# Reordering of the query projection around the sliding-window key preparation in the even mixer, and scheduling priority of the odd mixer's input norm

A Trainium2 kernel in Tile, reviewed for correctness before it was run.

## The reference

~~~python
import math
import jax, jax.numpy as jnp
from jax import lax
import numpy as np
D_MODEL = 2048
BATCH = 1
SEQ = 256
DEPTH = 2
HEAD_DIM = 64
BLOCK = 128
EPS = 1e-6
H_A = D_MODEL // (2 * HEAD_DIM)
Q_LORA = D_MODEL // 4
KV_LORA = D_MODEL // 8
IDX_HEADS = 16
IDX_DIM = 64
TOPK_MAX = 256
TOPK_DIV = 4
H_B = D_MODEL // (2 * HEAD_DIM)
KV_B = H_B // 8
WINDOW = 128
H_C = D_MODEL // HEAD_DIM
N_BUCKETS = 32
MAX_DISTANCE = 1024
D_FF = 128 * (-(-(8 * D_MODEL // 3) // 128))
CONV_WIDTH = 3
PLE_DIM = 256
W_IN_EVEN = Q_LORA + KV_LORA + IDX_DIM + IDX_HEADS + H_B * HEAD_DIM + 2 * KV_B * HEAD_DIM
W_IN_ODD = 3 * H_C * HEAD_DIM + H_C
N_EVEN = (DEPTH + 1) // 2
N_ODD = DEPTH // 2
kernel_name = "hybrid_dsa_swa_fox_convffn_trunk"
def rms_norm(x, g):
    xf = x.astype(jnp.float32)
    y = xf * lax.rsqrt(jnp.mean(xf * xf, axis=-1, keepdims=True) + EPS)
    return y.astype(x.dtype) * g
def rel_bucket(dist):
    n = jnp.maximum(dist, 0)
    exact = N_BUCKETS // 2
    nf = jnp.maximum(n, 1).astype(jnp.float32)
    large = exact + (jnp.log(nf / exact) / math.log(MAX_DISTANCE / exact)
                     * (N_BUCKETS - exact)).astype(jnp.int32)
    large = jnp.minimum(large, N_BUCKETS - 1)
    return jnp.where(n < exact, n, large)
def to_blocks(t):
    b, s = t.shape[:2]
    return jnp.moveaxis(t.reshape((b, s // BLOCK, BLOCK) + t.shape[2:]), 1, 0)
def from_blocks(o):
    nb, b, q, f = o.shape
    return jnp.moveaxis(o, 0, 1).reshape(b, nb * q, f)
def dsa_attention(c_q, c_kv, k_idx, w_idx, cq_g, ckv_g, w_uq, q_g, w_qidx, w_uv, bias_tab):
    B, S, _ = c_q.shape
    nb = S // BLOCK
    topk = min(TOPK_MAX, S // TOPK_DIV)
    cq = rms_norm(c_q, cq_g)
    kv = rms_norm(c_kv, ckv_g)
    q = rms_norm((cq @ w_uq).reshape(B, S, H_A, KV_LORA), q_g)
    q_idx = (cq @ w_qidx).reshape(B, S, IDX_HEADS, IDX_DIM)
    idx_scale = (IDX_DIM * IDX_HEADS) ** -0.5
    att_scale = KV_LORA ** -0.5
    pos = jnp.arange(S)
    def block(args):
        n, q_b, qi_b, wi_b = args
        t = n * BLOCK + jnp.arange(BLOCK)
        dots = jax.nn.relu(jnp.einsum('bqhd,bsd->bqhs', qi_b, k_idx))
        score = jnp.einsum('bqh,bqhs->bqs', wi_b, dots).astype(jnp.float32) * idx_scale
        score = jnp.where(pos[None, None, :] <= t[None, :, None], score, -jnp.inf)
        _, sel = lax.top_k(score, topk)
        kv_sel = jax.vmap(lambda kvb, ib: kvb[ib])(kv, sel)
        dist = t[None, :, None] - sel
        bias = jnp.moveaxis(bias_tab[rel_bucket(dist)], 3, 1)
        logits = (jnp.einsum('bqhc,bqkc->bhqk', q_b, kv_sel).astype(jnp.float32) * att_scale
                  + bias.astype(jnp.float32))
        logits = jnp.where((dist >= 0)[:, None], logits, -jnp.inf)
        probs = jax.nn.softmax(logits, axis=-1).astype(kv.dtype)
        o_lat = jnp.einsum('bhqk,bqkc->bqhc', probs, kv_sel)
        o = jnp.einsum('bqhc,hcd->bqhd', o_lat, w_uv)
        return o.reshape(B, BLOCK, H_A * HEAD_DIM)
    out = lax.map(block, (jnp.arange(nb), to_blocks(q), to_blocks(q_idx), to_blocks(w_idx)))
    return from_blocks(out)
def swa_sink_attention(q, k, v, q_g, k_g, sinks, bias_tab):
    B, S, _ = q.shape
    nb = S // BLOCK
    G = H_B // KV_B
    q = rms_norm(q.reshape(B, S, H_B, HEAD_DIM), q_g).reshape(B, nb, BLOCK, KV_B, G, HEAD_DIM)
    k = rms_norm(k.reshape(B, S, KV_B, HEAD_DIM), k_g)
    v = v.reshape(B, S, KV_B, HEAD_DIM)
    def band(t):
        tb = jnp.pad(t, ((0, 0), (BLOCK, 0), (0, 0), (0, 0))).reshape(B, nb + 1, BLOCK, KV_B, HEAD_DIM)
        return jnp.concatenate([tb[:, :-1], tb[:, 1:]], axis=2)
    kb, vb = band(k), band(v)
    i = jnp.arange(BLOCK)[:, None]
    j = jnp.arange(2 * BLOCK)[None, :]
    dist = i + BLOCK - j
    key_pos = jnp.arange(nb)[:, None, None] * BLOCK - BLOCK + j[None]
    mask = (dist >= 0) & (dist < WINDOW) & (key_pos >= 0)
    bias = jnp.moveaxis(bias_tab[rel_bucket(dist)], -1, 0).reshape(KV_B, G, BLOCK, 2 * BLOCK)
    logits = (jnp.einsum('bnqhgd,bnkhd->bnhgqk', q, kb).astype(jnp.float32) * HEAD_DIM ** -0.5
              + bias.astype(jnp.float32))
    logits = jnp.where(mask[None, :, None, None], logits, -jnp.inf)
    sink = jnp.broadcast_to(sinks.reshape(KV_B, G, 1, 1).astype(jnp.float32), logits.shape[:-1] + (1,))
    probs = jax.nn.softmax(jnp.concatenate([logits, sink], axis=-1), axis=-1)[..., :-1].astype(v.dtype)
    o = jnp.einsum('bnhgqk,bnkhd->bnqhgd', probs, vb)
    return o.reshape(B, S, H_B * HEAD_DIM)
def forgetting_attention(proj, f_bias, q_g, k_g):
    B, S, _ = proj.shape
    nb = S // BLOCK
    HD = H_C * HEAD_DIM
    q, k, v, f = jnp.split(proj, [HD, 2 * HD, 3 * HD], axis=-1)
    q = rms_norm(q.reshape(B, S, H_C, HEAD_DIM), q_g)
    k = rms_norm(k.reshape(B, S, H_C, HEAD_DIM), k_g)
    v = v.reshape(B, S, H_C, HEAD_DIM)
    log_f = jax.nn.log_sigmoid((f + f_bias).astype(jnp.float32))
    cum = jnp.cumsum(log_f, axis=1)
    cum_k = jnp.moveaxis(cum, 2, 1)
    pos = jnp.arange(S)
    scale = HEAD_DIM ** -0.5
    def block(args):
        n, q_b, c_b = args
        t = n * BLOCK + jnp.arange(BLOCK)
        decay = jnp.moveaxis(c_b, 2, 1)[..., None] - cum_k[:, :, None, :]
        logits = jnp.einsum('bqhd,bshd->bhqs', q_b, k).astype(jnp.float32) * scale + decay
        logits = jnp.where(pos[None, :] <= t[:, None], logits, -jnp.inf)
        probs = jax.nn.softmax(logits, axis=-1).astype(v.dtype)
        return jnp.einsum('bhqs,bshd->bqhd', probs, v).reshape(B, BLOCK, HD)
    out = lax.map(block, (jnp.arange(nb), to_blocks(q), to_blocks(cum)))
    return from_blocks(out)
def conv_ffn(h, w_up, conv_w, w_down):
    u = h @ w_up
    C = u.shape[-1]
    u = lax.conv_general_dilated(u, conv_w[:, None, :], window_strides=(1,),
                                 padding=[(CONV_WIDTH - 1, 0)],
                                 dimension_numbers=('NWC', 'WIO', 'NWC'),
                                 feature_group_count=C)
    gate, up = jnp.split(u, 2, axis=-1)
    return (jax.nn.silu(gate) * up) @ w_down
def setup_inputs(seed: int = 0) -> dict:
    key = jax.random.key(seed)
    ks = iter(jax.random.split(key, 40))
    f32 = jnp.float32
    D = D_MODEL
    def w(shape, fan_in):
        return jax.random.normal(next(ks), shape, f32) * fan_in ** -0.5
    def gain(shape):
        return 1.0 + 0.02 * jax.random.normal(next(ks), shape, f32)
    def normal(shape, s):
        return s * jax.random.normal(next(ks), shape, f32)
    return {
        "x": jax.random.normal(next(ks), (BATCH, SEQ, D), f32),
        "p": jax.random.normal(next(ks), (DEPTH, BATCH, SEQ, PLE_DIM), f32),
        "attn_norm": gain((DEPTH, D)),
        "ffn_norm": gain((DEPTH, D)),
        "ple_norm": gain((DEPTH, D)),
        "rel_bias": normal((N_BUCKETS, H_A + H_B), 0.3),
        "w_in_even": w((N_EVEN, D, W_IN_EVEN), D),
        "a_cq_norm": gain((N_EVEN, Q_LORA)),
        "a_ckv_norm": gain((N_EVEN, KV_LORA)),
        "a_w_uq": w((N_EVEN, Q_LORA, H_A * KV_LORA), Q_LORA),
        "a_q_norm": gain((N_EVEN, KV_LORA)),
        "a_w_qidx": w((N_EVEN, Q_LORA, IDX_HEADS * IDX_DIM), Q_LORA),
        "a_w_uv": w((N_EVEN, H_A, KV_LORA, HEAD_DIM), KV_LORA),
        "b_q_norm": gain((N_EVEN, HEAD_DIM)),
        "b_k_norm": gain((N_EVEN, HEAD_DIM)),
        "b_sinks": normal((N_EVEN, H_B), 1.0),
        "w_out_even": w((N_EVEN, D, D), D),
        "w_in_odd": w((N_ODD, D, W_IN_ODD), D),
        "c_forget_bias": 2.5 + normal((N_ODD, H_C), 1.0),
        "c_q_norm": gain((N_ODD, HEAD_DIM)),
        "c_k_norm": gain((N_ODD, HEAD_DIM)),
        "w_out_odd": w((N_ODD, D, D), D),
        "w_up": w((DEPTH, D, 2 * D_FF), D),
        "ffn_conv": w((DEPTH, CONV_WIDTH, 2 * D_FF), CONV_WIDTH),
        "w_down": w((DEPTH, D_FF, D), D_FF),
        "w_ple_gate": w((DEPTH, D, D), D),
        "w_ple_proj": w((DEPTH, PLE_DIM, D), PLE_DIM),
    }
def reference(x, p, attn_norm, ffn_norm, ple_norm, rel_bias, w_in_even, a_cq_norm, a_ckv_norm,
              a_w_uq, a_q_norm, a_w_qidx, a_w_uv, b_q_norm, b_k_norm, b_sinks, w_out_even,
              w_in_odd, c_forget_bias, c_q_norm, c_k_norm, w_out_odd, w_up, ffn_conv, w_down,
              w_ple_gate, w_ple_proj):
    bias_a = rel_bias[:, :H_A]
    bias_b = rel_bias[:, H_A:]
    o1 = Q_LORA
    o2 = o1 + KV_LORA
    o3 = o2 + IDX_DIM
    o4 = o3 + IDX_HEADS
    o5 = o4 + H_B * HEAD_DIM
    o6 = o5 + KV_B * HEAD_DIM
    for i in range(DEPTH):
        h = rms_norm(x, attn_norm[i])
        if i % 2 == 0:
            e = i // 2
            proj = h @ w_in_even[e]
            c_q, c_kv, k_idx, w_idx, qb, kb, vb = jnp.split(proj, [o1, o2, o3, o4, o5, o6], axis=-1)
            y_a = dsa_attention(c_q, c_kv, k_idx, w_idx, a_cq_norm[e], a_ckv_norm[e], a_w_uq[e],
                                a_q_norm[e], a_w_qidx[e], a_w_uv[e], bias_a)
            y_b = swa_sink_attention(qb, kb, vb, b_q_norm[e], b_k_norm[e], b_sinks[e], bias_b)
            y = jnp.concatenate([y_a, y_b], axis=-1) @ w_out_even[e]
        else:
            o = i // 2
            y = forgetting_attention(h @ w_in_odd[o], c_forget_bias[o], c_q_norm[o], c_k_norm[o]) @ w_out_odd[o]
        x = x + y
        x = x + conv_ffn(rms_norm(x, ffn_norm[i]), w_up[i], ffn_conv[i], w_down[i])
        gate = jax.nn.sigmoid(rms_norm(x, ple_norm[i]) @ w_ple_gate[i])
        x = x + gate * (p[i] @ w_ple_proj[i])
    return x
_drawn_inputs = setup_inputs
def setup_inputs(seed=0):
    import zlib
    import numpy as np
    out = dict(_drawn_inputs(seed))
    spreads = {}
    factors = {'ffn_norm': 3.075,
     'ple_norm': 200.0,
     'a_cq_norm': 3.537,
     'a_ckv_norm': 8.0,
     'a_q_norm': 8.0,
     'b_q_norm': 8.0,
     'b_k_norm': 8.0,
     'b_sinks': 142.38,
     'c_q_norm': 28.377,
     'c_k_norm': 29.17,
     'c_forget_bias': 5.779}
    for name, (base, spread) in spreads.items():
        noise = np.random.default_rng([zlib.crc32(name.encode()), seed]).standard_normal(out[name].shape)
        drawn = base * np.exp(spread * noise) if base else spread * noise
        out[name] = __import__('jax').numpy.asarray(drawn.astype(out[name].dtype))
    for name, factor in factors.items():
        out[name] = (out[name] * factor).astype(out[name].dtype)
    return out
~~~

## The kernel before

This version passed the check below.

Parts that the change does not touch are left out, as marked.

~~~python
import itertools
from contextlib import ExitStack
import concourse.bass as bass
import concourse.tile as tile
from concourse import mybir
from concourse._compat import with_exitstack
from concourse.masks import make_identity
F32 = mybir.dt.float32
F32R = mybir.dt.float32r
I32 = mybir.dt.int32
AF = mybir.ActivationFunctionType
ALU = mybir.AluOpType
AX = mybir.AxisListType
P = 128
S = 256
NT = S // P
D = 2048
KD = D // P
HD = 64
EPS = 1e-6
H_A = 16
H_B = 16
H_C = 32
Q_LORA = 512
KV_LORA = 256
IDX_H = 16
TOPK = 64
D_FF = 5504
NFB = D_FF // P
PLE = 256
NB = 32
RV = 384
NEG = -1e30
MAXNEG = -3.0e38
CAUSAL = -1.0e37
PR = 300
CWB = 96
ATW = 528
HR = 6
UP_BANKS = ("mm", "qk")
MAGIC = float(0x5F3759DF)
BANKS = dict(mm=3, o=1, qk=2, ax=2)
@with_exitstack
def trunk(ctx, tc, t, onehot, out):
    nc = tc.nc
    PSUM = bass.MemoryType.PSUM
    const = ctx.enter_context(tc.tile_pool(name="const", bufs=1))
    wp = ctx.enter_context(tc.tile_pool(name="wp", bufs=3))
    gp = ctx.enter_context(tc.tile_pool(name="gp", bufs=1))
    sm = ctx.enter_context(tc.tile_pool(name="sm", bufs=3))
    work = ctx.enter_context(tc.tile_pool(name="work", bufs=2))
    pp = ctx.enter_context(tc.tile_pool(name="pp", bufs=1, space=PSUM))
    dram = ctx.enter_context(tc.tile_pool(name="dram", bufs=1, space=bass.MemoryType.DRAM))
    ident = const.tile([P, P], F32, name="ident")
    make_identity(nc, ident)
    def bcast_rows(ap1d, n):
        return bass.AP(tensor=ap1d.tensor, offset=ap1d.offset, ap=[[0, P], [1, n]])
    def psum(tag="ax"):
        return pp.tile([P, 512], F32, tag=tag, name="ps_" + tag, bufs=BANKS[tag])
    def rsqrt(dst, src, n, scale, post=1.0):
        v, y, a = (sm.tile([P, NT, 8], F32, tag="rq_" + c, name="rq_" + c)[:, :, :n] for c in "vya")
# ... lines 62 to 73 left out
    xt = [const.tile([P, NT, 512], F32, name=f"x{j}") for j in range(4)]
# ... lines 75 to 82 left out
    def load(src, k0, nk, c0, ncols):
        n = nk * ncols
        raw = wp.tile([P, 2048], F32, tag="raw", name="raw", bufs=3)
# ... lines 86 to 88 left out
    def granule(src, k0, nk, c0, ncols):
        key = (src.tensor.name, src.offset, k0, nk, c0, ncols)
        v = ahead.pop(key) if key in ahead else load(src, k0, nk, c0, ncols)
        his, los = [], []
        hk = max(1, nk // 2)
        for z in range(0, nk, hk):
            m = min(hk, nk - z)
            hi = wp.tile([P, 1024], F32R, tag="whi", name="whi", bufs=5)[:, :m * ncols].rearrange("p (k c) -> p k c", k=m)
            lo = wp.tile([P, 1024], F32R, tag="wlo", name="wlo", bufs=5)[:, :m * ncols].rearrange("p (k c) -> p k c", k=m)
# ... lines 98 to 130 left out
    def make_ht(name):
        h = HT()
        h.t = [gp.tile([P, 4, 2, S], F32R, tag=f"ht{j}", name=f"{name}{j}") for j in range(4)]
# ... lines 134 to 143 left out
    def load_gain(gain, j):
        g = gp.tile([P, 512], F32, tag="gbc", name="gain", bufs=2)
        nc.sync.dma_start(g, bcast_rows(gain[j * 512:(j + 1) * 512], 512))
        return g
    def norm(gain, name, loaded=()):
        h = make_ht(name)
        rstd = sm.tile([P, NT], F32, tag="rstd", name="rstd")
        h.rstd = [rstd[:, b:b + 1] for b in range(NT)]
        accs = sm.tile([P, NT, 4], F32, tag="ssx", name="ssx")
        for j in range(4):
            g = loaded[j] if j < len(loaded) else load_gain(gain, j)
            for b in range(NT):
                xg = work.tile([P, 512], F32, tag="xg", name="xg")
                nc.vector.tensor_tensor(xg, xs[b][j], g, op=ALU.mult)
                transpose_split(h, j, b, xg)
                junk = work.tile([P, 512], F32, tag="junk", name="junk")
                nc.scalar.activation(junk, xs[b][j], AF.Square, accum_out=accs[:, b, j:j + 1])
        tot = sm.tile([P, NT], F32, tag="sst", name="sst")
# ... lines 162 to 192 left out
    def attention(pool, heads, b, qk, logits, vv, y_out, halves, extra=0, mask=None):
# ... lines 194 to 197 left out
        nl = sm.tile([P, 8], F32, tag="att_l", name="att_l", bufs=2)[:, :nh]
        rl = sm.tile([P, 8], F32, tag="att_r", name="att_r", bufs=2)[:, :nh]
        def front(grps):
            per = len(grps[0])
            pss = [psum("qk") for _ in grps]
            ss = [pool.tile([P, ATW], F32, tag="att_s", name="att_s", bufs=4)[:, :per * (n + extra)]
# ... lines 204 to 208 left out
            for grp, ps, s in zip(grps, pss, ss):
# ... lines 210 to 213 left out
                nm = sm.tile([P, 4], F32, tag="att_m", name="att_m", bufs=4)[:, :per]
# ... lines 215 to 224 left out
        def back(grps, ss):
            per = len(grps[0])
            pTs = []
            for s in ss:
# ... lines 229 to 233 left out
                pT = pool.tile([P, 512], F32, tag="att_p", name="att_p", bufs=2)
# ... lines 235 to 261 left out
    def ssq_heads(pool, ps, nh, dst):
        sq = work.tile([P, 512], F32, tag="junk", name="junk")
        nc.scalar.activation(sq[:, :nh * HD], ps, AF.Square)
        nc.vector.tensor_reduce(dst, sq[:, :nh * HD].rearrange("p (h d) -> p h d", h=nh), axis=AX.X, op=ALU.add)
    def heads_rstd(ssq, n, rx, width, post=1.0):
        r = sm.tile([P, NT, 8], F32, tag="hr", name="hr", bufs=HR)[:, :, :n]
        tmp = sm.tile([P, NT, 8], F32, tag="hrt", name="hrt")[:, :, :n]
# ... lines 269 to 274 left out
    def even_mixer(i, e):
        W = t["w_in_even"][e]
        with ExitStack() as es:
            ev = es.enter_context(tc.tile_pool(name="ev", bufs=1))
            def bias_tile(h0, nh):
                tl = ev.tile([P, 1024], F32, tag="toe", name="toe", bufs=2).rearrange("p (h c) -> p h c", h=nh)
                src = bass.AP(tensor=rvd.tensor, offset=rvd.offset + h0 * RV, ap=[[1, P], [RV, nh], [1, S]])
                nc.sync.dma_start(tl, src)
                return tl
            def key_bias(toe, m, n):
                v = toe[:, m, :n]
                return bass.AP(tensor=v.tensor, offset=v.offset + n - 1, ap=[v.ap[0], [-1, n]])
            gains = []
            for j in range(4):
                if j < 2:
                    gains.append(load_gain(t["attn_norm"][i], j))
                load_x(j)
                if j < 2:
                    key = (W.tensor.name, W.offset, 2 * j, 2, 0, Q_LORA)
                    ahead[key] = load(W, 2 * j, 2, 0, Q_LORA)
            h = norm(t["attn_norm"][i], "n0", gains)
            rx = h.rstd
            gq = gp.tile([P, 512], F32, tag="gbc", name="gq", bufs=2)
            nc.sync.dma_start(gq, bcast_rows(t["a_cq_norm"][e], Q_LORA))
            gkv = gp.tile([P, 512], F32, tag="gbc", name="gkv", bufs=2)[:, :KV_LORA]
            nc.sync.dma_start(gkv, bcast_rows(t["a_ckv_norm"][e], KV_LORA))
            cq = HT()
            cq.hi = ev.tile([P, 4, S], F32R, name="cq_hi")
            cq.lo = ev.tile([P, 4, S], F32R, name="cq_lo")
            ps = moving(W, 0, Q_LORA, h.lhs, KD, 2)
            ss = sm.tile([P, NT, 1], F32, tag="ssq", name="ssq")
            cs = []
            for b in range(NT):
                c = work.tile([P, 512], F32, tag="xg", name="xg")
                cs.append(c)
                nc.scalar.copy(c, ps[b])
                junk = work.tile([P, 512], F32, tag="junk", name="junk")
                nc.scalar.activation(junk, c, AF.Square, accum_out=ss[:, b])
            r = heads_rstd(ss, 1, rx, Q_LORA)
            for b in range(NT):
                c = cs[b]
                nc.vector.scalar_tensor_tensor(c, c, r[:, b], gq, op0=ALU.mult, op1=ALU.mult)
                pt = psum()
                for k in range(4):
                    nc.tensor.transpose(pt[:, k * P:(k + 1) * P], c[:, k * P:(k + 1) * P], ident)
                split_evict(cq.hi[:, :, b * P:(b + 1) * P], cq.lo[:, :, b * P:(b + 1) * P],
                            pt.rearrange("p (a c) -> p a c", a=4))
            cq_lhs = lambda k, b: (cq.hi[:, k, b * P:(b + 1) * P], cq.lo[:, k, b * P:(b + 1) * P])
            ot = ev.tile([P, 1024], F32, tag="toe", name="oh", bufs=2)[:NB + 1]
            oh = ot[:, :2 * RV].rearrange("p (a m) -> p a m", a=2)
            tab = ot[:, 2 * RV:2 * RV + H_A + H_B]
            nc.vector.memset(tab, NEG)
            nc.sync.dma_start(tab[:NB], t["rel_bias"])
            nc.sync.dma_start(oh, onehot)
            rvd = dram.tile([H_A + H_B, RV], F32, name="rvd")
            for m in range(2):
                pr = psum()
                nc.tensor.matmul(pr[:16, :RV], tab[:, m * 16:(m + 1) * 16], oh[:, m, :], start=True, stop=True)
                rv = ev.tile([P, ATW], F32, tag="att_s", name="rv", bufs=4)[:16, :RV]
                nc.scalar.copy(rv, pr[:16, :RV])
                nc.gpsimd.dma_start(rvd[m * 16:(m + 1) * 16, :], rv)
            qg_col = ev.tile([P, 16], F32, name="qg_col")[:, :2]
            nc.sync.dma_start(qg_col, t["a_q_norm"][e].rearrange("(k p) -> p k", p=P))
            kvT = ev.tile([P, 2, S], F32, name="kvT")
            kvgT = ev.tile([P, 2, S], F32, name="kvgT")
            kiT = ev.tile([P, S], F32, name="kiT")
            wix = [ev.tile([P, IDX_H], F32, name=f"wix{b}") for b in range(NT)]
            o1 = Q_LORA
            n2 = KV_LORA + HD + IDX_H
            ps = moving(W, o1, n2, h.lhs, KD)
            ss = sm.tile([P, NT, 1], F32, tag="ssq", name="ssq")
            raws = []
            for b in range(NT):
                raw = work.tile([P, 512], F32, tag="y", name="rawkv")
                raws.append(raw)
                nc.scalar.copy(raw[:, :n2], ps[b])
                junk = work.tile([P, 512], F32, tag="junk", name="junk")
                nc.scalar.activation(junk[:, :KV_LORA], raw[:, :KV_LORA], AF.Square, accum_out=ss[:, b])
            r = heads_rstd(ss, 1, rx, KV_LORA)
            for b in range(NT):
                raw = raws[b]
                kv = work.tile([P, 512], F32, tag="xg", name="xg")
                nc.vector.scalar_tensor_tensor(kv[:, :KV_LORA], raw[:, :KV_LORA], r[:, b], gkv, op0=ALU.mult, op1=ALU.mult)
                nc.vector.tensor_scalar(kv[:, KV_LORA:KV_LORA + P].rearrange("p (a d) -> p a d", a=2),
                                        raw[:, None, KV_LORA:KV_LORA + HD].to_broadcast([P, 2, HD]),
                                        rx[b], None, op0=ALU.mult)
                nc.vector.tensor_scalar(wix[b], raw[:, KV_LORA + HD:n2], rx[b], (HD * IDX_H) ** -0.5,
                                        op0=ALU.mult, op1=ALU.mult)
                pt = psum()
                for k in range(3):
                    nc.tensor.transpose(pt[:, k * P:(k + 1) * P], kv[:, k * P:(k + 1) * P], ident)
                nc.vector.tensor_copy(kvT[:, :, b * P:(b + 1) * P], pt[:, :2 * P].rearrange("p (a c) -> p a c", a=2))
                for k in range(2):
                    nc.scalar.activation(kvgT[:, k, b * P:(b + 1) * P], pt[:, k * P:(k + 1) * P], AF.Copy,
                                         scale=qg_col[:, k:k + 1])
                nc.vector.tensor_copy(kiT[:, b * P:(b + 1) * P], pt[:, 2 * P:3 * P])
            Wqi = t["a_w_qidx"][e]
            qiT = [ev.tile([P, 4, S], F32, tag="qT", name="qiT", bufs=6) for _ in range(2)]
            for c in range(2):
                hi, lo = granule(Wqi, 0, 4, c * 512, 512)
                for f in range(0, 4, 2):
                    pq = psum()
                    for ff in range(2):
                        cols = slice((f + ff) * P, (f + ff + 1) * P)
                        for k in range(4):
                            for m, (l, r) in enumerate(((hi, cq.hi), (hi, cq.lo), (lo, cq.hi))):
                                nc.tensor.matmul(pq[:, ff * S:(ff + 1) * S], l[k][:, cols], r[:, k, :],
                                                 start=k == 0 and m == 0, stop=k == 3 and m == 2)
                    nc.scalar.copy(qiT[c][:, f:f + 2, :], pq.rearrange("p (a c) -> p a c", a=2))
            h_qa = {}
            def proj_a(c):
                qT = []
                rqs = sm.tile([P, NT, 4], F32, tag="rqa", name="rqa", bufs=4)
                sqs = sm.tile([P, NT, 4], F32, tag="sqa", name="sqa")
                for cc in range(2):
                    ps = moving(t["a_w_uq"][e], (c * 2 + cc) * 512, 512, cq_lhs, 4)
                    qTc = ev.tile([P, 4, S], F32, tag="qT", name="qaT", bufs=6)
                    qT.append(qTc)
                    for b in range(NT):
                        qr = work.tile([P, 512], F32, tag="xg", name="xg")
                        nc.scalar.copy(qr, ps[b])
                        for z in range(2):
                            junk = work.tile([P, 512], F32, tag="junk", name="junk")
                            nc.scalar.activation(junk[:, :256], qr[:, z * 256:(z + 1) * 256], AF.Square,
                                                 accum_out=sqs[:, b, cc * 2 + z:cc * 2 + z + 1])
                        transpose_to(qTc[:, :, b * P:(b + 1) * P], qr, 4)
                rsqrt(rqs, sqs, 4, 1.0 / KV_LORA, post=KV_LORA ** -0.5)
                h_qa[c] = qT, rqs
            proj_a(0)
            sel = []
            with tc.high_priority(offset=PR):
                for b in range(NT):
                    n = P * (b + 1)
                    acc = ev.tile([P, S], F32, name=f"score{b}")
                    nc.gpsimd.memset(acc[:, :n], 0.0)
                    nc.gpsimd.affine_select(acc[:, b * P:n], acc[:, b * P:n], pattern=[[-1, P]], compare_op=ALU.is_ge,
                                            fill=CAUSAL, base=0, channel_multiplier=1)
                    for grps in head_groups(IDX_H, n, True):
                        pds = [psum("qk") for _ in grps]
                        for g, m, hh in alternate(grps):
                            q0 = (hh % 2) * HD
                            nc.tensor.matmul(pds[g][:, m * n:(m + 1) * n], qiT[hh // 8][q0:q0 + HD, (hh % 8) // 2, b * P:(b + 1) * P],
                                             kiT[q0:q0 + HD, :n], start=True, stop=True)
                        for grp, pd in zip(grps, pds):
                            rl = ev.tile([P, ATW], F32, tag="att_s", name="relu", bufs=4)[:, :512]
                            nc.scalar.activation(rl, pd, AF.Relu)
                            for m, hh in enumerate(grp):
                                nc.vector.scalar_tensor_tensor(acc[:, :n], rl[:, m * n:(m + 1) * n],
                                                               wix[b][:, hh:hh + 1], acc[:, :n],
                                                               op0=ALU.mult, op1=ALU.add)
                    m8 = ev.tile([P, 16], F32, tag="m8", name="m8", bufs=2)[:, :8]
                    for _ in range(TOPK // 8):
                        nc.vector.max(m8, acc[:, :n])
                        nc.vector.match_replace(acc[:, :n], m8, acc[:, :n], MAXNEG)
                    nc.vector.tensor_scalar(acc[:, :n], acc[:, :n], MAXNEG, -NEG, op0=ALU.is_equal, op1=ALU.mult)
                    nc.vector.tensor_scalar(acc[:, :n], acc[:, :n], NEG, None, op0=ALU.add)
                    sel.append(acc)
            o5 = Q_LORA + KV_LORA + HD + IDX_H + H_B * HD
            ps = moving(W, o5, 4 * HD, h.lhs, KD)
            bg = ev.tile([P, 16], F32, name="bg")[:, :2]
            for m, nm in enumerate(("b_q_norm", "b_k_norm")):
                for z in range(2):
                    nc.sync.dma_start(bg[z * HD:(z + 1) * HD, m:m + 1], t[nm][e].rearrange("(d o) -> d o", o=1))
            nc.vector.tensor_tensor(bg[:, 0:1], bg[:, 0:1], bg[:, 1:2], op=ALU.mult)
            kbT = ev.tile([P, 2, S], F32, name="kbT")
            vB = ev.tile([P, NT, 2 * HD], F32, name="vB")
            sk = sm.tile([P, NT, 2], F32, tag="sk", name="sk")
            kks = []
            for b in range(NT):
                kk = work.tile([P, 512], F32, tag="xg", name="xg")
                kks.append(kk)
                nc.scalar.copy(kk[:, 2 * P:3 * P], ps[b][:, :P])
                nc.scalar.activation(vB[:, b, :], ps[b][:, P:], AF.Copy, scale=rx[b])
                ssq_heads(ev, kk[:, 2 * P:3 * P], 2, sk[:, b])
            rk = heads_rstd(sk, 2, rx, HD)
            for b in range(NT):
                kk = kks[b]
                for g in range(2):
                    nc.vector.tensor_scalar(kk[:, g * P:(g + 1) * P].rearrange("p (a d) -> p a d", a=2),
                                            kk[:, None, 2 * P + g * HD:2 * P + (g + 1) * HD].to_broadcast([P, 2, HD]),
                                            rk[:, b, g:g + 1], None, op0=ALU.mult)
                transpose_to(kbT[:, :, b * P:(b + 1) * P], kk, 2, scale=bg[:, 0:1])
            proj_a(1)
            vA = ev.tile([P, NT, H_A * HD], F32, name="vA")
            for c in range(2):
                wuv = ev.tile([P, 1024], F32, tag="toe", name="wuv", bufs=2)
                wuv = wuv.rearrange("p (k h d) -> p k h d", k=2, h=8)
                for k in range(2):
                    nc.sync.dma_start(wuv[:, k], t["a_w_uv"][e][c * 8:(c + 1) * 8, k * P:(k + 1) * P, :].rearrange("h c d -> c h d"))
                for b in range(NT):
                    pv = psum()
                    for k in range(2):
                        nc.tensor.matmul(pv, kvT[:, k, b * P:(b + 1) * P], wuv[:, k].rearrange("p h d -> p (h d)"),
                                         start=k == 0, stop=k == 1)
                    nc.scalar.copy(vA[:, b, c * 512:(c + 1) * 512], pv)
            ya = {}
            def att_a(c):
                qT, rqs = h_qa[c]
                toe = bias_tile(c * 4, 4)
                def qk(hh, b, n):
                    return [(qT[(hh % 4) // 2][:, (hh % 2) * 2 + k, b * P:(b + 1) * P], kvgT[:, k, :n]) for k in range(2)]
                def logits(s, ps_, hh, b, n):
                    nc.vector.scalar_tensor_tensor(s[:, :n], ps_, rqs[:, b, hh % 4:hh % 4 + 1], key_bias(toe, hh % 4, n),
                                                   op0=ALU.mult, op1=ALU.add)
                for b in range(NT):
                    if c % 2 == 0:
                        ya[b] = ev.tile([P, 512], F32, tag="yA", name="yA", bufs=2)
                    attention(ev, list(range(c * 4, c * 4 + 4)), b, qk, logits,
                              lambda hh, kb: vA[:, kb, hh * HD:(hh + 1) * HD], ya[b][:, (c % 2) * 256:(c % 2 + 1) * 256],
                              False, mask=sel[b])
                    if c % 2:
                        split_to(yT, c // 2, b, ya[b])
            sink = ev.tile([P, H_B], F32, name="sink")
            nc.sync.dma_start(sink, bcast_rows(t["b_sinks"][e], H_B))
            def proj_b(c):
                ps = moving(W, Q_LORA + KV_LORA + HD + IDX_H + c * 512, 512, h.lhs, KD)
                qbT = ev.tile([P, 4, S], F32, tag="qT", name="qbT", bufs=6)
                sq = sm.tile([P, NT, 8], F32, tag="sq8", name="sq8")
                for b in range(NT):
                    qr = work.tile([P, 512], F32, tag="xg", name="xg")
                    nc.scalar.copy(qr, ps[b])
                    ssq_heads(ev, qr, 8, sq[:, b])
                    transpose_to(qbT[:, :, b * P:(b + 1) * P], qr, 4)
                rqs = heads_rstd(sq, 8, rx, HD, post=HD ** -0.5)
                return qbT, rqs
            def att_b(c, qbT, rqs):
                toes = [bias_tile(H_A + c * 8 + m * 4, 4) for m in range(2)]
                def qk(hh, b, n):
                    z = (hh % 2) * HD
                    return [(qbT[z:z + HD, (hh % 8) // 2, b * P:(b + 1) * P], kbT[z:z + HD, c, :n])]
                def logits(s, ps_, hh, b, n):
                    nc.vector.scalar_tensor_tensor(s[:, :n], ps_, rqs[:, b, hh % 8:hh % 8 + 1],
                                                   key_bias(toes[(hh % 8) // 4], hh % 4, n), op0=ALU.mult, op1=ALU.add)
                    nc.gpsimd.tensor_copy(s[:, n:n + 1], sink[:, hh:hh + 1])
                for b in range(NT):
                    y = work.tile([P, 512], F32, tag="y", name="y")
                    attention(ev, list(range(c * 8, c * 8 + 8)), b, qk, logits,
                              lambda hh, kb: vB[:, kb, c * HD:(c + 1) * HD], y, True, extra=1)
                    split_to(yT, 2 + c, b, y)
            def out_part(g):
                for j in range(4):
                    a = Acc(512, 4)
                    a.add(t["w_out_even"][e], j * 512, yT.lhs, list(range(4 * g, 4 * g + 4)), 4)
                    residual_add(j, a.ps)
            with tc.high_priority(offset=PR):
                att_a(0)
            qb = [proj_b(c) for c in range(2)]
            yT = make_ht("y")
            with tc.high_priority(offset=PR):
                att_a(1)
            proj_a(2)
            proj_a(3)
            with tc.high_priority(offset=PR):
                att_a(2)
            out_part(0)
            with tc.high_priority(offset=PR):
                att_a(3)
                att_b(0, *qb[0])
            out_part(1)
            with tc.high_priority(offset=PR):
                att_b(1, *qb[1])
            out_part(2)
            out_part(3)
    def odd_mixer(i, o):
        W = t["w_in_odd"][o]
        HDC = H_C * HD
        with ExitStack() as es:
            od = es.enter_context(tc.tile_pool(name="od", bufs=1))
            h = norm(t["attn_norm"][i], "n1")
            rx = h.rstd
            cg = od.tile([P, 16], F32, name="cg")[:, :2]
            for m, nm in enumerate(("c_q_norm", "c_k_norm")):
                for zz in range(2):
                    nc.sync.dma_start(cg[zz * HD:(zz + 1) * HD, m:m + 1], t[nm][o].rearrange("(d o) -> d o", o=1))
            nc.vector.tensor_tensor(cg[:, 0:1], cg[:, 0:1], cg[:, 1:2], op=ALU.mult)
            ys = [[od.tile([P, 512], F32, name=f"yc{b}_{g}") for g in range(4)] for b in range(NT)]
            def proj_q(g):
                ps = moving(W, g * 512, 512, h.lhs, KD)
                qT = od.tile([P, 4, S], F32, tag="qT", name="qT", bufs=2)
                sq = sm.tile([P, NT, 8], F32, tag="sq8", name="sq8")
                for b in range(NT):
                    qr = work.tile([P, 512], F32, tag="xg", name="xg")
                    nc.scalar.copy(qr, ps[b])
                    ssq_heads(od, qr, 8, sq[:, b])
                    transpose_to(qT[:, :, b * P:(b + 1) * P], qr, 4)
                rqs = heads_rstd(sq, 8, rx, HD, post=HD ** -0.5)
                return qT, rqs
            def proj_kv(g):
                kT = od.tile([P, 4, S], F32, tag="kT", name="kT", bufs=2)
                v = od.tile([P, NT, 512], F32, tag="v", name="v", bufs=2)
                ps = moving(W, HDC + g * 512, 512, h.lhs, KD)
                sq = sm.tile([P, NT, 8], F32, tag="sq8", name="sq8")
                krs = []
                for b in range(NT):
                    kr = work.tile([P, 512], F32, tag="xg", name="xg")
                    krs.append(kr)
                    nc.scalar.copy(kr, ps[b])
                    ssq_heads(od, kr, 8, sq[:, b])
                rk = heads_rstd(sq, 8, rx, HD)
                for b in range(NT):
                    kr = krs[b].rearrange("p (h d) -> p h d", h=8)
                    nc.vector.tensor_tensor(kr, kr, rk[:, b, :, None].to_broadcast([P, 8, HD]), op=ALU.mult)
                    transpose_to(kT[:, :, b * P:(b + 1) * P], krs[b], 4, scale=cg[:, 0:1])
                ps = moving(W, 2 * HDC + g * 512, 512, h.lhs, KD)
                for b in range(NT):
                    nc.scalar.activation(v[:, b, :], ps[b], AF.Copy, scale=rx[b])
                return kT, v
            def att(g, qT, rqs, kT, v):
                def qk(hh, b, n, qT=qT, kT=kT):
                    z0 = (hh % 2) * HD
                    return [(qT[z0:z0 + HD, (hh % 8) // 2, b * P:(b + 1) * P], kT[z0:z0 + HD, (hh % 8) // 2, :n])]
                for b in range(NT):
                    n = P * (b + 1)
                    nh = 1024 // n
                    for h0 in range(g * 8, g * 8 + 8, nh):
                        dec = od.tile([P, 1024], F32, tag="dec", name="dec", bufs=3).rearrange("p (h c) -> p h c", h=nh)
                        nc.sync.dma_start(dec, bass.AP(tensor=cumd.tensor, offset=cumd.offset + h0 * S,
                                                       ap=[[0, P], [S, nh], [1, n]]))
                        for m in range(nh):
                            nc.gpsimd.tensor_scalar(dec[:, m, :], dec[:, m, :], -1.0, cqs[:, b, h0 + m:h0 + m + 1],
                                                    op0=ALU.mult, op1=ALU.add)
                        nc.gpsimd.affine_select(dec[:, :, b * P:n], dec[:, :, b * P:n], pattern=[[0, nh], [-1, P]],
                                                compare_op=ALU.is_ge, fill=NEG, base=0, channel_multiplier=1)
                        def logits(s, ps_, hh, b, n):
                            nc.vector.scalar_tensor_tensor(s[:, :n], ps_, rqs[:, b, hh % 8:hh % 8 + 1], dec[:, hh % nh, :],
                                                           op0=ALU.mult, op1=ALU.add)
                        f0 = (h0 % 8) * HD
                        attention(od, list(range(h0, h0 + nh)), b, qk, logits,
                                  lambda hh, kb, v=v: v[:, kb, (hh % 8) * HD:(hh % 8 + 1) * HD],
                                  ys[b][g][:, f0:f0 + nh * HD], True)
            def out_part(g):
                for j in range(4):
                    a = Acc(512, 4)
                    a.add(t["w_out_odd"][o], j * 512, yT.lhs, list(range(4 * g, 4 * g + 4)), 4)
                    residual_add(j, a.ps)
            q0 = proj_q(0)
            fb = od.tile([H_C, 16], F32, name="fb")[:, :1]
            nc.sync.dma_start(fb, t["c_forget_bias"][o].rearrange("(d o) -> d o", o=1))
            hi, lo = granule(W, 0, KD, 3 * HDC, H_C)
            pf = psum()
            for k in range(KD):
                rh, rl = h.rhs(k)
                for m, (l, r) in enumerate(((hi, rh), (hi, rl), (lo, rh))):
                    nc.tensor.matmul(pf[:H_C, :S], l[k], r, start=k == 0 and m == 0, stop=k == KD - 1 and m == 2)
            scr = [od.tile([P, 4, S], F32, tag=tg, name="fscr", bufs=2) for tg in ("kT", "kT", "qT")]
            scr = [q[:H_C, m, :] for q in scr for m in range(4)]
            rb = scr.pop()
            bcast_cols(rb, rx)
            z = scr.pop()
            nc.vector.tensor_tensor(z, pf[:H_C, :S], rb, op=ALU.mult)
            nc.vector.tensor_scalar(z, z, fb, None, op0=ALU.add)
            az = scr.pop()
            nc.vector.scalar_tensor_tensor(az, z, -1.0, z, op0=ALU.mult, op1=ALU.max)
            ee = scr.pop()
            nc.scalar.activation(ee, az, AF.Exp, scale=-1.0)
            u = scr.pop()
            nc.vector.tensor_scalar(u, ee, 1.0, None, op0=ALU.add)
            res = scr.pop()
            nc.vector.scalar_tensor_tensor(res, u, -1.0, ee, op0=ALU.add, op1=ALU.subtract)
            ru = scr.pop()
            nc.vector.reciprocal(ru, u)
            nc.vector.tensor_tensor(res, res, ru, op=ALU.mult)
            lu = scr.pop()
            nc.scalar.activation(lu, u, AF.Ln)
            nc.vector.tensor_tensor(lu, lu, res, op=ALU.subtract)
            nc.vector.scalar_tensor_tensor(z, z, 0.0, lu, op0=ALU.min, op1=ALU.subtract)
            ones = scr.pop()
            nc.gpsimd.memset(ones, 1.0)
            cum = scr.pop()
            nc.vector.tensor_tensor_scan(cum, ones, z, 0.0, op0=ALU.mult, op1=ALU.add)
            cumd = dram.tile([H_C, S], F32, name="cumd")
            nc.gpsimd.dma_start(cumd, cum)
            cqs = od.tile([P, NT, H_C], F32, name="cqs")
            pc = psum()
            for b in range(NT):
                nc.tensor.transpose(pc[:, b * H_C:(b + 1) * H_C], cum[:, b * P:(b + 1) * P], ident[:H_C, :H_C])
            nc.vector.tensor_copy(cqs, pc[:, :NT * H_C].rearrange("p (a c) -> p a c", a=NT))
            pr = [q0 + proj_kv(0)]
            for g in range(1, 4):
                with tc.high_priority(offset=PR):
                    att(g - 1, *pr[g - 1])
                pr.append(proj_q(g) + proj_kv(g))
            yT = make_ht("yc")
            with tc.high_priority(offset=PR):
                att(3, *pr[3])
            for g in range(4):
                for b in range(NT):
                    split_to(yT, g, b, ys[b][g])
                if g >= 2:
                    for m in range(3) if g == 2 else [3]:
                        out_part(m)
    def ple_project(i, ff):
        pd = dram.tile([S, D], F32, tag=f"pled{i}", name="pled")
        pT = HT()
        pT.hi = ff.tile([P, 2, S], F32R, tag="ghi0", name="pT_hi")
        pT.lo = ff.tile([P, 2, S], F32R, tag="glo0", name="pT_lo")
        for b in range(NT):
            pl = work.tile([P, 512], F32, tag="xg", name="xg")
            nc.sync.dma_start(pl[:, :PLE], t["p"][i, 0, b * P:(b + 1) * P, :])
            pt = psum()
            for k in range(2):
                nc.tensor.transpose(pt[:, k * P:(k + 1) * P], pl[:, k * P:(k + 1) * P], ident)
            split_evict(pT.hi[:, :, b * P:(b + 1) * P], pT.lo[:, :, b * P:(b + 1) * P],
                        pt[:, :2 * P].rearrange("p (a c) -> p a c", a=2))
        lhs = lambda k, b: (pT.hi[:, k, b * P:(b + 1) * P], pT.lo[:, k, b * P:(b + 1) * P])
        for j in range(4):
            ps = moving(t["w_ple_proj"][i], j * 512, 512, lhs, 2)
            for b in range(NT):
                st = work.tile([P, 512], F32, tag="y", name="y")
# ... lines 684 to 686 left out
    def ffn(i):
        with ExitStack() as es:
            ff = es.enter_context(tc.tile_pool(name=f"ff{i}", bufs=1))
            pd = ple_project(i, ff)
            with tc.high_priority(offset=PR):
                h = norm(t["ffn_norm"][i], "nf")
            cw = ff.tile([P, 3, CWB], F32, name="cw")[:, :, :2 * NFB]
            cr = ff.tile([2 * NFB, 3, P], F32, name="cr")
# ... lines 695 to 699 left out
            rb = ff.tile([P, S], F32, name="rb")
# ... lines 701 to 703 left out
            for part in parts:
                g_hi, g_lo = {}, {}
                f = 0
                while f < len(part):
# ... lines 708 to 710 left out
                    for base in (0, NFB):
# ... lines 712 to 723 left out
                        u = ff.tile([P, 2, S], F32, tag="u", name="u", bufs=4)
                        un = ff.tile([P, 2, S], F32, tag="un", name="un", bufs=2)
# ... lines 726 to 738 left out
                    sg = ff.tile([P, 2, S], F32, tag="sg", name="sg", bufs=2)
                    nc.scalar.activation(sg[:, :nf], us[0][:, :nf], AF.Silu)
                    nc.vector.tensor_tensor(sg[:, :nf], sg[:, :nf], us[1][:, :nf], op=ALU.mult)
                    ghi = ff.tile([P, 2, S], F32R, tag=f"ghi{f}", name="ghi")
                    glo = ff.tile([P, 2, S], F32R, tag=f"glo{f}", name="glo")
# ... lines 744 to 755 left out
    def ple_gate(i, pd, last):
        with tc.high_priority(offset=PR):
            h = norm(t["ple_norm"][i], "np")
        for j in range(4):
            ps = moving(t["w_ple_gate"][i], j * 512, 512, h.lhs, KD)
            w = 256 if last and j == 3 else 512
            for b in range(NT):
                pp = work.tile([P, 512], F32, tag="y", name="pp")
                nc.sync.dma_start(pp, pd[b * P:(b + 1) * P, j * 512:(j + 1) * 512])
                gt = work.tile([P, 512], F32, tag="junk", name="gt")
# ... lines 766 to 779 left out
_INS = ["x", "p", "attn_norm", "ffn_norm", "ple_norm", "rel_bias", "w_in_even", "a_cq_norm", "a_ckv_norm", "a_w_uq",
# ... lines 781 to 796 left out
def kernel(**inputs):
# ... lines 798 to 804 left out
    for name in _INS:
        a = _np.ascontiguousarray(inputs[name])
        arrays[f"in_{name}_dram"] = a
        args[name] = nc.dram_tensor(f"in_{name}_dram", a.shape, _mybir.dt.from_np(a.dtype), kind="ExternalInput").ap()
    oh = _bucket_onehot()
    arrays["in_onehot_dram"] = oh
    oh_ap = nc.dram_tensor("in_onehot_dram", oh.shape, _mybir.dt.float32, kind="ExternalInput").ap()
    out = nc.dram_tensor("out_0_dram", (1, S, D), _mybir.dt.float32, kind="ExternalOutput").ap()
    with _tile.TileContext(nc, schedule_with_timeline_sim=True) as tc:
        trunk(tc, args, oh_ap, out)
    r = _run(nc, [arrays], core_ids=[0])
    return r.results[0]["out_0_dram"]
~~~

## The change

The change keeps TensorE busier in two places. In the even mixer, the second latent-query projection `proj_a(1)` is issued right after the sliding-window keys and values leave PSUM. Its matmuls can then fill the time in which the key norms are computed and applied. In the odd mixer, the input norm is traced under `tc.high_priority(offset=PR)`, as the FFN and PLE norms already are, so that its transposes feed the first projection sooner.

~~~diff
--- before.py
+++ after.py
@@ -445,17 +445,17 @@
                 kks.append(kk)
                 nc.scalar.copy(kk[:, 2 * P:3 * P], ps[b][:, :P])
                 nc.scalar.activation(vB[:, b, :], ps[b][:, P:], AF.Copy, scale=rx[b])
                 ssq_heads(ev, kk[:, 2 * P:3 * P], 2, sk[:, b])
+            proj_a(1)
             rk = heads_rstd(sk, 2, rx, HD)
             for b in range(NT):
                 kk = kks[b]
                 for g in range(2):
                     nc.vector.tensor_scalar(kk[:, g * P:(g + 1) * P].rearrange("p (a d) -> p a d", a=2),
                                             kk[:, None, 2 * P + g * HD:2 * P + (g + 1) * HD].to_broadcast([P, 2, HD]),
                                             rk[:, b, g:g + 1], None, op0=ALU.mult)
                 transpose_to(kbT[:, :, b * P:(b + 1) * P], kk, 2, scale=bg[:, 0:1])
-            proj_a(1)
             vA = ev.tile([P, NT, H_A * HD], F32, name="vA")
             for c in range(2):
                 wuv = ev.tile([P, 1024], F32, tag="toe", name="wuv", bufs=2)
                 wuv = wuv.rearrange("p (k h d) -> p k h d", k=2, h=8)
@@ -539,9 +539,10 @@
         W = t["w_in_odd"][o]
         HDC = H_C * HD
         with ExitStack() as es:
             od = es.enter_context(tc.tile_pool(name="od", bufs=1))
-            h = norm(t["attn_norm"][i], "n1")
+            with tc.high_priority(offset=PR):
+                h = norm(t["attn_norm"][i], "n1")
             rx = h.rstd
             cg = od.tile([P, 16], F32, name="cg")[:, :2]
             for m, nm in enumerate(("c_q_norm", "c_k_norm")):
                 for zz in range(2):
~~~

## The check

The check is the build for the chip, then a run in the instruction-level simulator with its race detector on. The run must end, and the outputs must be finite and agree with the reference within bounds. The ways it can end:

A. it passes
B. a data race: two accesses to the same memory (SBUF, PSUM or DRAM) that nothing orders, a PSUM bank conflict among them
C. a semaphore race: a wait that different increments can meet, or an increment or clear that is not ordered with a wait and can change what the wait sees
D. deadlock or hang: instructions wait on each other for ever, whether the build finds the cycle, the simulator stops, or the run times out
E. NaN or inf turns up in an output or on the way
F. wrong values: finite, but they differ from the reference by more than the check allows
G. a read of memory that was never written or still holds another tile's data, or an access out of bounds
H. the build refuses the kernel: no space, an operand or instruction that the hardware rules do not allow, or a check of the builder such as low-precision accumulation
I. the chip stops the program with an error

## The review, before the run

**Slots of `xg` in the even mixer (highest risk).** `work` is opened with `bufs=2`, and no `xg` request overrides that, so the tag has two slots.

The key loop runs NT = 2 trips. Each trip writes a new `kk` of tag `xg` with `nc.scalar.copy(kk[:, 2 * P:3 * P], ps[b][:, :P])`, so both slots are taken. Neither is finished. The later loop `kk = kks[b]` writes `kk[:, g * P:(g + 1) * P]`, reads `kk[:, None, 2 * P + ...]` and transposes `kk`. A tile is released only after all its accessors, so both slots stay held until those transposes.

`proj_a(1)` now sits between the two loops. It asks for 2 × 2 = 4 more `xg` tiles through `qr = work.tile([P, 512], F32, tag="xg", name="xg")`. The first `nc.scalar.copy(qr, ps[b])` needs `kks[0]` or `kks[1]` to be released.

**Can the scheduler run the second key loop first?** It may reorder ready work, but tiles of one tag are first written in code order. These tags then block the key loop:

- `rq_v`, `rq_y`, `rq_a`: `proj_a(1)` ends in `rsqrt(rqs, sqs, 4, ...)`, which takes these tiles. `sqs` comes from Square over all four `qr` tiles. `heads_rstd(sk, 2, rx, HD)` now follows it. Its body is partly hidden, but it almost certainly calls `rsqrt`, so its `rq_*` tiles queue behind those of `proj_a(1)`.
- PSUM tag `ax`: `transpose_to` is hidden, but the visible transposes all use `psum()`, whose default is `ax`. The four `transpose_to(qTc..., qr, 4)` calls would first-write their `ax` tiles before `transpose_to(kbT..., kk, 2, ...)` does.

Either edge closes the cycle. `qr` waits for the release of `kk`. `kk` waits for `rk` and its own transposes. Those wait for tiles queued behind `proj_a(1)`'s `rq_*` or `ax` tiles, which need `qr`. More free banks in `ax` would not help, since the block is order and not count.

In the old order the second key loop finished with `kks` before `proj_a(1)` asked for `xg`, so the chain ran forward. `proj_kv` in the odd mixer keeps that safe form: two `krs`, then `heads_rstd`, then the transposes, with no other `xg` request between.

**Other resources of the moved call.**
- `qT`, `bufs=6`: two `qiT`, two from `proj_a(0)` and two from `proj_a(1)` make exactly six, unchanged by the move.
- `rqa` (`bufs=4`) and `sqa` (3): enough.
- `sk`, tag `sk` in `sm`: not touched by `proj_a`; safe.
- Projection banks: the key/value `ps` are fully read by the copy and the `vB` activation before `proj_a(1)`; safe.
- `junk`: each tile is consumed at once; safe.
- `toe`: `wuv` requests come after both pieces in either order; safe.

**Odd mixer priority.** `norm` has the same body and operands. The `ht0..3` tiles wait for the previous `np` readers, which come earlier and do not depend on this norm. `ffn` and `ple_gate` already wrap `norm` this way. Priority changes choice among ready work, not dependencies; safe.

**Races, reads, numerics.** Tile generates the semaphores, and no access pattern, dtype or operand changes. `kk[:, :2 * P]` is still written before its transpose. The arithmetic is the same, so finite wrong values have no source.

**Least trusted place:** `proj_a(1)` between the filling and the draining of `kks`. Only slot allocation out of code order in the `rq_*` and `ax` tags would save it. The cycle should be found while scheduling at build time, before the simulator starts.

A 6%, B 1%, C 0.5%, D 89%, E 0.5%, F 1%, G 1%, H 1%, I 0%.

Forecast: D.

## The result

The version deadlocked.

~~~text
DeadlockException: Deadlock detected!
Tile toe_1426 (needed by I-1427, InstDMACopy from kernel.py::282) is waiting for a slot of tag 'toe' (without tag= or offset=, a tile's tag is its name) of pool 'ev' (bufs=2); all of that tag's slots are held by wuv_1402, wuv_1413.
Tile gain_3677 (needed by I-3678, InstDMACopy from kernel.py::146) is waiting for a slot of tag 'gbc' of pool 'gp' (bufs=2); all of that tag's slots are held by gain_3629, gain_3653.
Tile ps_qk_1490 (needed by I-1492, InstMatmult from kernel.py::208) is waiting for a slot of tag 'qk' of pool 'pp' (bufs=2); all of that tag's slots are held by ps_qk_1432, ps_qk_1474.
Tile xg_1267 (needed by I-1268, InstTensorCopy from kernel.py::395) is waiting for a slot of tag 'xg' (without tag= or offset=, a tile's tag is its name) of pool 'work' (bufs=2); all of that tag's slots are held by xg_1216, xg_1222.
Tile ps_mm_1292 (needed by I-1315, InstMatmult from kernel.py::121) is waiting for a slot of tag 'mm' of pool 'pp' (bufs=3); all of that tag's slots are held by ps_mm_1230, ps_mm_1231, ps_mm_1291.
Tile raw_1714 (needed by I-1715, InstDMACopy from kernel.py::87) is waiting for a slot of tag 'raw' (without tag= or offset=, a tile's tag is its name) of pool 'wp' (bufs=3); all of that tag's slots are held by raw_1565, raw_1599, raw_1633.
Tile whi_1571 (needed by I-1573, InstTensorCopy from kernel.py::98) is waiting for a slot of tag 'whi' (without tag= or offset=, a tile's tag is its name) of pool 'wp' (bufs=5); all of that tag's slots are held by whi_1295, whi_1299, whi_1533, whi_1537, whi_1567.
If the tiles on a line above must be live at the same time, raise bufs= for their tag or give some of them another tag.
  line 814, in kernel: with _tile.TileContext(nc, schedule_with_timeline_sim=True) as tc:
~~~

## The repair

A later version passed the same check. Against the failing version:

~~~diff
--- before.py
+++ after.py
@@ -435,19 +435,19 @@
             for m, nm in enumerate(("b_q_norm", "b_k_norm")):
                 for z in range(2):
                     nc.sync.dma_start(bg[z * HD:(z + 1) * HD, m:m + 1], t[nm][e].rearrange("(d o) -> d o", o=1))
             nc.vector.tensor_tensor(bg[:, 0:1], bg[:, 0:1], bg[:, 1:2], op=ALU.mult)
             kbT = ev.tile([P, 2, S], F32, name="kbT")
             vB = ev.tile([P, NT, 2 * HD], F32, name="vB")
             sk = sm.tile([P, NT, 2], F32, tag="sk", name="sk")
             kks = []
             for b in range(NT):
-                kk = work.tile([P, 512], F32, tag="xg", name="xg")
+                kk = work.tile([P, 512], F32, tag="y", name="kk")
                 kks.append(kk)
                 nc.scalar.copy(kk[:, 2 * P:3 * P], ps[b][:, :P])
                 nc.scalar.activation(vB[:, b, :], ps[b][:, P:], AF.Copy, scale=rx[b])
                 ssq_heads(ev, kk[:, 2 * P:3 * P], 2, sk[:, b])
             proj_a(1)
             rk = heads_rstd(sk, 2, rx, HD)
             for b in range(NT):
                 kk = kks[b]
                 for g in range(2):
~~~

## Why

**The lines.** `kk = work.tile([P, 512], F32, tag="xg", name="xg")` runs in two trips. The pool `work` has `bufs=2`, so both slots of `xg` then belong to `kks`. The change put `proj_a(1)` after this loop and before the loop that reads `kk = kks[b]`. Inside it, `qr = work.tile([P, 512], F32, tag="xg", name="xg")` asks for four more tiles of that tag.

**The order in code.**
1. The two `kk` are filled. These are the holders, `xg_1216` and `xg_1222`.
2. `proj_a(1)` runs its first `moving`, which fits `ps_mm_1230` and `ps_mm_1231`. It then asks for `qr`. This is the waiter, `xg_1267`, written at line 395, which counts out to `nc.scalar.copy(qr, ps[b])`. Both holders precede it, so it is the first `qr` of the call.
3. `heads_rstd(sk, ...)` and the second key loop come last. Only there are the `kk` read for the last time, by the `tensor_scalar` and `transpose_to(kbT...)`.

So the waiter needs the release of holders whose last readers stand after it in code. That alone is not a deadlock, because ready work may be reordered.

**What closes the cycle.** Tiles of one tag are first written in code order. The `transpose_to` calls on `qr` and on `kk` go through the same helper, so the PSUM tiles for `kk` queue behind those for `qr`. The `kk` transposes therefore wait for `qr`, and `qr` waits for `kk`.

The body of `transpose_to` is left out, but the message supports `ax`. `toe_1426` is the `bias_tile` request (line 282). It waits for `wuv_1402` and `wuv_1413`, which come earlier in code. The readers of `wuv` are matmuls into `pv = psum()`, and the default tag there is `ax`. Their other operand, `kvT`, was written long before. No line says that `ax` ran out of slots, so those matmuls are best explained as queued behind earlier `ax` tiles that were never written.

**The other lines of the message follow from this.**
- `ps_mm_1292` waits for one of the three banks. `ps_mm_1230` and `ps_mm_1231` still await the copies into `qr`, and `ps_mm_1291` was taken by the next `moving`.
- `ps_qk_1490` waits for `ps_qk_1432` and `ps_qk_1474`. Their `logits` need the `toe` tile, which comes before all three in code.
- `raw` and `gain` are weight and gain loads, and `whi` is a split of a loaded weight, all held up downstream.

**The repair.** Its only changed line is `kk = work.tile([P, 512], F32, tag="y", name="kk")`. In the visible lines of the even mixer, tag `y` is used earlier by `rawkv`, whose readers all precede this loop, and later by `att_b`. No visible line of `proj_a` asks for it. The `kks` now hold both `y` slots while `qr` cycles through the two `xg` slots, so `qr` is transposed first and `kk` after it. This is a cure: the reordering stays and the cycle is gone. The check passed.

The `tc.high_priority(offset=PR)` around the odd mixer's norm is unchanged in the passing version. It is not the cause.

**Not settled.** The evidence does not show whether `rq_*` is a second closing edge, because the call inside `heads_rstd` is left out. It also does not say which norm the `gain` tiles belong to. Moving `proj_a(1)` back, as in the earlier passing version, would also break the cycle. No run shown here tries that move together with the new norm priority, or a larger `bufs` for `xg`.

## On a chip

No program comes out of the build: the exception is raised as `TileContext` closes, so nothing reaches a chip. The Trainium skill's page "Debugging Trainium Hangs" lists an unsatisfiable set of dependencies or semaphore waits as a cause of a kernel hang. Waits laid out in this order would be such a set, but no run shows it.

## The review in hindsight

The review chose the right letter and the right place. The deciding step was to count `xg`: two slots, two live `kks`, then `proj_a(1)` "asks for 2 × 2 = 4 more `xg` tiles" before the drain. It then asked whether the scheduler could run the second key loop first, and closed that escape with the rule that tiles of one tag are first written in code order. The contrast with `proj_kv`, which requests no other `xg` between filling and draining, was sound. It also placed the failure before the simulator, as the message does.

There is one small weakness. It listed the `rq_*` edge first, although that edge rests on a call inside `heads_rstd` that is left out. The `transpose_to` edge is firmer, because the same helper serves both `qr` and `kk`, whatever its PSUM tag. The review flagged both as resting on hidden lines, so this did not mislead it.

## What to carry to other kernels

When a block of code moves between a loop that fills tiles and the loop that drains them, list every tag the moved block requests and compare it with the tiles still live across it. If the live tiles already fill all `bufs` of a shared tag, ask whether their last readers can run first. They cannot if those readers need another tag, such as a shared PSUM tag, whose earlier tiles belong to the moved block and can be first written only after the moved block gets the slot it waits for. Giving the long-lived tiles a tag that the moved block does not use removed the cycle here and kept the reordering.
